# A change to a kernel

A Trainium2 kernel in raw Bass for eight cores. Each change is traced through the code before it is run; then its result is given, and at the end why.

## The inputs

From the reference program:

~~~python
D_MODEL = 1024
BATCH = 8
SEQ = 4096
DEPTH = 1
HEAD_DIM = 64
DIL_PAIRS = ((128, 1), (512, 4), (2048, 16))
DIL_HEADS_PER_GROUP = 4
DIL_HEADS = DIL_HEADS_PER_GROUP * len(DIL_PAIRS)
DIL_WIDTH = DIL_HEADS * HEAD_DIM
DIL_OUT = DIL_HEADS_PER_GROUP * HEAD_DIM
DIL_QBLOCK = 64
NA_HEADS = 8
NA_WIDTH = NA_HEADS * HEAD_DIM
GRID_W = 64
NA_KH_MAX = 8
NA_KW = 16
NA_QC = 16
NA_KC = NA_QC + NA_KW
N_EXPERTS = 16
EC_CAPACITY_FACTOR = 2
EXPERT_FF = 1024
ROPE_THETA = 10000.0
EPS = 1e-6
SPLIT_SIZES = (DIL_WIDTH, DIL_WIDTH, DIL_WIDTH, NA_WIDTH, NA_WIDTH, NA_WIDTH, D_MODEL, D_MODEL)
IN_COLS = sum(SPLIT_SIZES)
SPLIT_POINTS = tuple(sum(SPLIT_SIZES[:i + 1]) for i in range(len(SPLIT_SIZES) - 1))
def setup_inputs(seed: int = 0) -> dict:
    key = jax.random.key(seed)
    ks = jax.random.split(key, 16)
    f32 = jnp.float32
    def nrm(k, shape, scale):
        return jax.random.normal(k, shape, f32) * scale
    def gain(k, shape):
        return 1.0 + 0.05 * jax.random.normal(k, shape, f32)
    L = DEPTH
    return {
        'x': nrm(ks[0], (BATCH, SEQ, D_MODEL), 1.0),
        'norm1_g': gain(ks[1], (L, D_MODEL)),
        'w_in': nrm(ks[2], (L, D_MODEL, IN_COLS), D_MODEL ** -0.5),
        'dil_q_norm_g': gain(ks[3], (L, HEAD_DIM)),
        'dil_k_norm_g': gain(ks[4], (L, HEAD_DIM)),
        'na_q_norm_g': gain(ks[5], (L, HEAD_DIM)),
        'na_k_norm_g': gain(ks[6], (L, HEAD_DIM)),
        'na_rpb': nrm(ks[7], (L, NA_HEADS, 2 * NA_KH_MAX - 1, 2 * NA_KW - 1), 0.1),
        'w_dil_branch': nrm(ks[8], (L, DIL_OUT, D_MODEL), DIL_OUT ** -0.5),
        'w_na_branch': nrm(ks[9], (L, NA_WIDTH, D_MODEL), NA_WIDTH ** -0.5),
        'w_out': nrm(ks[10], (L, D_MODEL, D_MODEL), D_MODEL ** -0.5),
        'norm2_g': gain(ks[11], (L, D_MODEL)),
        'w_router': nrm(ks[12], (L, D_MODEL, N_EXPERTS), D_MODEL ** -0.5),
        'w_gate': nrm(ks[13], (L, N_EXPERTS, D_MODEL, EXPERT_FF), D_MODEL ** -0.5),
        'w_up': nrm(ks[14], (L, N_EXPERTS, D_MODEL, EXPERT_FF), D_MODEL ** -0.5),
        'w_down': nrm(ks[15], (L, N_EXPERTS, EXPERT_FF, D_MODEL), EXPERT_FF ** -0.5),
    }
~~~

## The kernel

This version passes the check below. Parts that the changes do not touch are left out, as marked.

~~~python
import itertools
import numpy as np
from contextlib import ExitStack
import concourse.bass as bass
import concourse.mybir as mybir
from concourse.bass_utils import run_bass_kernel_spmd
F32 = mybir.dt.float32
BF16 = mybir.dt.bfloat16
I32 = mybir.dt.int32
U32 = mybir.dt.uint32
AF = mybir.ActivationFunctionType
ALU = mybir.AluOpType
AX = mybir.AxisListType
S = 4096
D = 1024
# ... lines 16 to 31 left out
NA_ECOLS = _o
C_IDENT, C_BONES, C_RMAT, C_ONES, C_TRIU = 0, 128, 256, 384, 512
# ... lines 34 to 41 left out
def host_consts():
# ... lines 43 to 56 left out
    q2 = np.arange(512)[None, :] % 256
# ... lines 58 to 73 left out
    cosT = np.tile(cos, (4, 1))
    sinT = np.tile(sin, (4, 1))
    negm = np.zeros((128, NA_ECOLS), np.float32)
# ... lines 77 to 100 left out
CW = 256
PRE = [1, 2, 3, 4, 6, 7, 9, 10, 12, 14]
def build_program():
    nc = bass.Bass("TRN2", target_bir_lowering=False)
    def din(name, shape, dt=F32):
        return nc.dram_tensor(name, list(shape), dt, kind="ExternalInput").ap()
    def dscr(name, shape, dt):
        return nc.dram_tensor(name, list(shape), dt, kind="Internal").ap()
# ... lines 109 to 112 left out
    g2_d = din("g2rep", [128, D])
# ... lines 114 to 116 left out
    negm_d = din("negm", [128, NA_ECOLS])
# ... lines 118 to 120 left out
    wo_d = din("w_out", [D, D])
    wr_d = din("w_router", [D, 32])
# ... lines 123 to 127 left out
    sgT_d = dscr("sgT", [2048, S], BF16)
    v_d = dscr("vtok", [S, 1280], BF16)
    h2_d = dscr("h2", [S, D], BF16)
    wcv_d = dscr("wcv", [len(PRE), 3, 128, 8, D], BF16)
    uid = [0]
    def sbuf(es, name, shape, dtype):
        uid[0] += 1
        return es.enter_context(nc.sbuf_tensor("sb%d_%s" % (uid[0], name), list(shape), dtype))
    def psum(es, name, shape, dtype):
        uid[0] += 1
        return es.enter_context(nc.psum_tensor("ps%d_%s" % (uid[0], name), list(shape), dtype))
    def sring(es, name, n, shape, dtype):
        return [sbuf(es, "%s%d" % (name, i), shape, dtype) for i in range(n)]
# ... lines 141 to 146 stand in the diff
            return [sem("%s%d" % (name, i)) for i in range(n)]
        cst = sbuf(es, "cst", [128, C_TOTAL], F32)
        cstb = sbuf(es, "cstb", [128, C_IOTA], BF16)
# ... lines 150 to 154 left out
        ident_b = cstb[:, C_IDENT:C_IDENT + 128]
# ... lines 156 to 172 left out
        N_CONV = 24 * len(PRE)
        conv_at = iter(range(N_CONV))
        def convert_next(e, n):
# ... lines 176 to 206 stand in the diff
        a_ln = sem("a_ln")
        a_rr = sem("a_rr")
        a_xn = sem("a_xn")
# ... lines 210 to 212 left out
        w_ld = sems("w_ld", 4)
        b_mm = sem("b_mm")
        b_vact = sem("b_vact")
        b_vdve = sem("b_vdve")
        b_sig = sem("b_sig")
        b_sq = sem("b_sq")
        b_ms = sem("b_ms")
        b_ln = sem("b_ln")
        b_rstd = sem("b_rstd")
        b_nrm = sem("b_nrm")
        b_rot = sem("b_rot")
        b_t1 = sem("b_t1")
        b_t2 = sem("b_t2")
        b_add = sem("b_add")
        stg_st = sems("stg_st", NSTG)
        vst_st = sems("vst_st", NVST)
        chunks = []
        for (nm, c0, wd) in W_SEGS:
# ... lines 231 to 233 left out
        for tb in range(8):
# ... lines 235 to 237 left out
        NB1 = len(itemsB)
        for ci, (nm, col0, off) in enumerate(chunks):
# ... lines 240 to 249 left out
        NB = len(itemsB)
        first_of = {}
        chunk_end = {}
        for (n, ci, kd, a, b) in itemsB:
            first_of.setdefault(ci, n)
            chunk_end[ci] = n + 1
        nv_act, nv_dve, ng, nq, nd, nst, nvs, npair = {}, {}, {}, {}, {}, {}, {}, {}
        c_va = c_vd = c_g = c_q = c_d = c_vs = c_pair = 0
        c_st = [0] * NSTG
        for (n, ci, kd, a, b) in itemsB:
# ... lines 260 to 266 left out
            if kd == 'g':
                c_g += 1
            if kd in 'nd':
                c_q += 1
            if kd == 'd':
                c_d += 1
            if kd != 'v':
                npair[n] = c_pair
                if b % 2 == 0:
                    c_st[c_pair % NSTG] += 1
                nst[n] = c_st[c_pair % NSTG]
# ... lines 278 to 283 stand in the diff
            return vst[v_slot(n, j) % NVST][:, j % 4, :]
        def v_free(e, n, j):
            k = v_slot(n, j)
            if k > NVST:
                e.wait_ge(vst_st[k % NVST], 16 * ((k - 1) // NVST))
        def stage(n, tb):
            return stg[npair[n] % NSTG][:, (tb % 2) * 512:(tb % 2) * 512 + 512]
        def stg_free(e, n, tb):
            if tb % 2 == 0 and nst[n] > 1:
                e.wait_ge(stg_st[npair[n] % NSTG], 16 * (nst[n] - 1))
        def psA_free(e, n):
            _, ci, kd, a, b = itemsB[n]
            if kd == 'v' and a % 2 == 0:
                e.wait_ge(b_vact, nv_act[n])
            elif kd == 'v':
                e.wait_ge(b_vdve, nv_dve[n])
            elif kd == 'g':
                e.wait_ge(b_sig, ng[n])
            else:
                e.wait_ge(b_nrm, nq[n])
        def load_wchunk(e, ci):
            nm, col0, off = chunks[ci]
            if ci >= 4:
                e.wait_ge(b_mm, chunk_end[ci - 4])
            e.dma_start(out=wbf[ci % 4][:],
                        in_=win_d[:, col0:col0 + CW].rearrange("(c p) n -> p c n", p=128)).then_inc(w_ld[ci % 4], 16)
        def load_x(e, t):
            if t >= 6:
                e.wait_ge(a_xn, t - 5)
            e.dma_start(out=xt[t % 6][:], in_=x_d[t * 128:(t + 1) * 128, :]).then_inc(a_xld[t % 6], 16)
        def A_norm_act(e, t):
# ... lines 315 to 318 left out
            e.activation(out=junk[:], in_=xt[k][:], func=AF.Square, accum_out=ss[k][:]).then_inc(a_ss, 1)
# ... lines 320 to 322 left out
            e.activation(out=ll[k][:], in_=ss[k][:], func=AF.Ln, scale=1.0 / D, bias=EPS).then_inc(a_ln, 1)
# ... lines 324 to 337 left out
        def B_v_sp(e, n, j):
            nm, col0, off = chunks[itemsB[n][1]]
# ... lines 340 to 481 left out
        def B_dve(e):
            e.wait_ge(cs_ld, 32)
            for i in range(NB1, NB + 3):
# ... lines 485 to 488 left out
                if NB1 <= i - 1 < NB:
                    n, ci, kd, j, tb = itemsB[i - 1]
                    if kd in 'nd':
# ... lines 492 to 502 left out
                        if chunks[ci][0] == 'kn':
                            a_ = psA[n % 4][:].rearrange("p (a m j) -> p m a j", a=8, m=4)
                            r_ = rstd[q % 2][:].rearrange("p (a m j) -> p m a j", a=8, m=4)
                            for m in range(4):
                                ins = e.scalar_tensor_tensor(out=dst[:, m * 128:(m + 1) * 128].rearrange("p (a j) -> p a j", j=16),
                                                             in0=a_[:, m], scalar=gcol, in1=r_[:, m], op0=ALU.mult, op1=ALU.mult)
                            ins.then_inc(b_nrm, 1)
                        else:
                            e.scalar_tensor_tensor(out=dst, in0=psA[n % 4][:], scalar=gcol, in1=rstd[q % 2][:],
                                                   op0=ALU.mult, op1=ALU.mult).then_inc(b_nrm, 1)
                if NB1 <= i - 3 < NB:
                    n, ci, kd, j, tb = itemsB[i - 3]
                    if kd == 'd':
# ... lines 516 to 519 left out
                        e.tensor_tensor(out=t2[d % 2][:], in0=rotps[d % 2][:], in1=sinT[:, tb * 512:(tb + 1) * 512],
                                        op=ALU.mult).then_inc(b_t2, 1)
                        e.wait_ge(b_t2, d)
                        e.wait_ge(b_t1, d)
                        stg_free(e, n, tb)
                        e.tensor_tensor(out=stage(n, tb), in0=t1[d % 2][:], in1=t2[d % 2][:], op=ALU.add).then_inc(b_add, 1)
        def B_pool(e):
            e.wait_ge(cs_ld, 32)
            for i in range(NB1, NB + 3):
# ... lines 529 to 532 left out
                if NB1 <= i - 3 < NB:
                    n, ci, kd, j, tb = itemsB[i - 3]
                    if kd == 'd':
                        d = nd[n]
                        e.wait_ge(b_nrm, nq[n])
                        if d > 2:
                            e.wait_ge(b_add, d - 2)
                        e.tensor_tensor(out=t1[d % 2][:], in0=qnb[d % 4][:], in1=cosT[:, tb * 512:(tb + 1) * 512],
                                        op=ALU.mult).then_inc(b_t1, 1)
                    if n % 2 == 0:
                        e.wait_ge(b_mm, n + 1)
                        convert_next(e, 1)
        def B_sp(e):
            for i in range(NB1, NB + 3):
# ... lines 547 to 552 stand in the diff
                        e.wait_ge(b_sig, ng[n])
                        B_store(e, n, sgT_d, SG_ROW[nm] + off + j * 128, tb)
                if NB1 <= i - 1 < NB:
                    n, ci, kd, j, tb = itemsB[i - 1]
                    nm, col0, off = chunks[ci]
                    if kd == 'n' and tb % 2 == 1:
                        e.wait_ge(b_nrm, nq[n])
                        B_store(e, n, qkT_d, QK_ROW[nm] + off + j * 128, tb)
                if NB1 <= i - 3 < NB:
                    n, ci, kd, j, tb = itemsB[i - 3]
                    nm, col0, off = chunks[ci]
                    if kd == 'd' and tb % 2 == 1:
                        e.wait_ge(b_add, nd[n])
                        B_store(e, n, qkT_d, QK_ROW[nm] + off + j * 128, tb)
# ... lines 567 to 590 stand in the diff
        esC.close()
        ones64 = cstb[:, C_ONES:C_ONES + 64]
        qd_ld = sems("qd_ld", 2)
        vg_ld = sems("vg_ld", 2)
        c_s = sem("c_s")
        c_exp = sem("c_exp")
        c_win = sem("c_win")
        c_y = sem("c_y")
        c_d = sem("c_d")
        c_ln = sem("c_ln")
        c_rd = sem("c_rd")
        c_yT = sem("c_yT")
        pairs = [(g, hp) for g in range(3) for hp in range(2)]
        itemsC = [(pi, r, jj) for pi, (g, hp) in enumerate(pairs) for r in range(GD[g]) for jj in range(S // GD[g] // 256)]
        NC_ = len(itemsC)
        end_c = {pi: max(n for n in range(NC_) if itemsC[n][0] == pi) + 1 for pi in range(6)}
        NWIN = 8 * 6
# ... lines 608 to 611 left out
        def c_pieces(n):
# ... lines 613 to 615 left out
            for a in range(2):
                j = 2 * jj + a
                lo, seen, hi = max(0, 128 * j - 64), (128 * j + 64 if j else 0), min(L, 128 * j + 192)
                for f, t in ((lo, seen), (seen, hi)):
                    while f < t:
                        t1 = min(t, (f // 512 + 1) * 512)
# ... lines 622 to 630 left out
        def C_load_V(e, g):
            d = GD[g]
            nblk = S // d // 128
            for r in range(d):
                e.dma_start(out=Vg[g % 2][:, r * nblk:(r + 1) * nblk, :],
                            in_=v_d[:, g * 256:(g + 1) * 256].rearrange("(j p r) c -> r p j c", p=128, r=d)[r]).then_inc(vg_ld[g % 2], 16)
        def C_load_pair(e, pi):
            g, hp = pairs[pi]
            k_ = pi % 2
            row = (4 * g + 2 * hp) * 64
            if pi >= 2:
# ... lines 642 to 651 stand in the diff
            C_load_pair(e, 3)
            e.wait_ge(c_win, 16)
# ... lines 654 to 661 stand in the diff
                    pi, r, jj = itemsC[i]
                    g, hp = pairs[pi]
                    d = GD[g]
                    k_ = pi % 2
                    L = S // d
                    if i == 0 or itemsC[i - 1][0] != pi:
                        e.wait_ge(qd_ld[k_], 32 * (pi // 2 + 1))
                    if i >= 2:
                        e.wait_ge(c_exp, i - 1)
                    sp_ = sps[i % 2]
                    q3 = qD[k_][:].rearrange("p (u r) -> p r u", r=d)
# ... lines 673 to 687 left out
                    ins.then_inc(c_s, 1)
                n = i - 1
                if n >= 0:
                    pi, r, jj = itemsC[n]
                    g, hp = pairs[pi]
# ... lines 693 to 695 left out
                    e.wait_ge(c_exp, n + 1)
                    for k, (a, f, w, win, o) in enumerate(c_pieces(n)):
                        first, last = c_first[win] == (n, k), c_last[win] == (n, k)
                        if first and win >= 2:
                            e.wait_ge(c_y, win - 1)
                            e.wait_ge(c_d, win - 1)
                        for bank, is_den in ((yo[win % 2], False), (do[win % 2], True)):
                            for s_ in range(2):
# ... lines 704 to 706 left out
                                ins = e.matmul(bank[ps_, o:o + w], lhsT=lhsT, rhs=pt[n % 3][:, s_, f:f + w], start=first, stop=last)
                        if last:
                            ins.then_inc(c_win, 1)
# ... lines 710 to 714 left out
            if g == 1:
                return buf.rearrange("p (u r) -> p r u", r=d)[:, w // 2, (w % 2) * 512:(w % 2) * 512 + 512]
            return buf.rearrange("p (u r) -> p r u", r=d)[:, 2 * w:2 * w + 2, :]
# ... lines 718 to 724 stand in the diff
                    f, t = c_cols(i)
                    e.wait_ge(c_s, i + 1)
                    e.activation(out=pt[i % 3][:, :, f:t], in_=sps[i % 2][:, :, f:t], func=AF.Exp, scale=0.125).then_inc(c_exp, 1)
                while nw < NWIN and c_last[nw][0] <= i - 2:
                    if nw >= 32:
                        z = nw - 32
                        e.wait_ge(c_d, nw + 1)
                        if z:
                            e.wait_ge(c_rd, z)
                        e.activation(out=lnd[:], in_=dsum[nw % 2][:], func=AF.Ln).then_inc(c_ln, 1)
                        e.wait_ge(c_ln, z + 1)
                        if z >= 2:
                            e.wait_ge(c_yT, z - 1)
                        e.activation(out=rdC[nw % 2][:], in_=lnd[:], func=AF.Exp, scale=-1.0).then_inc(c_rd, 1)
# ... lines 739 to 744 stand in the diff
                    e.wait_ge(c_win, w + 1)
                    ya, da = c_tokens(yacc[hp][:], w), c_tokens(dacc[hp][:], w)
                    yp, dp = c_like(yo[w % 2][:], w), c_like(do[w % 2][:], w)
                    if g == 0:
                        e.tensor_copy(out=da, in_=dp).then_inc(c_d, 1)
                        e.tensor_copy(out=ya, in_=yp).then_inc(c_y, 1)
                    elif g == 1:
                        e.wait_ge(c_d, 8 * hp + 8)
                        e.wait_ge(c_y, 8 * hp + 8)
                        e.tensor_tensor(out=da, in0=dp, in1=da, op=ALU.add).then_inc(c_d, 1)
                        e.tensor_tensor(out=ya, in0=yp, in1=ya, op=ALU.add).then_inc(c_y, 1)
                    else:
                        e.wait_ge(c_d, 16 + 8 * hp + 8)
                        e.wait_ge(c_y, 16 + 8 * hp + 8)
# ... lines 759 to 761 left out
                        e.tensor_tensor(out=c_like(dsum[w % 2][:], w), in0=dp, in1=da, op=ALU.add).then_inc(c_d, 1)
                        e.tensor_tensor(out=c_like(ysum[w % 2][:], w), in0=yp, in1=ya, op=ALU.add).then_inc(c_y, 1)
                z = w - 1 - 32
                if z >= 0:
                    g, hp = pairs[(w - 1) // 8]
                    e.wait_ge(c_rd, z + 1)
                    e.wait_ge(c_y, w)
# ... lines 769 to 799 stand in the diff
        d_eh = sem("d_eh")
        d_s = sem("d_s")
        d_exp = sem("d_exp")
        d_blk = sem("d_blk")
        d_ln = sem("d_ln")
# ... lines 805 to 812 left out
        def na_high(i):
            return (4, 8, 0) if i == 0 else ((7, 8, 0) if i < 7 else (7, 4, 0))
        def D_load_pair(e, hp):
# ... lines 816 to 847 stand in the diff
            ncol, c0 = NA_NCOL[m], NA_COL0[m]
            if first and blk >= 2:
                e.wait_ge(d_att, blk - 1)
            seen = NA_COL0[m - 1] + NA_NCOL[m - 1] - c0 if fresh and m else 0
            spans = [(0, seen), (seen, ncol)] if seen else [(0, ncol)]
            for is_den in (False, True):
                bank = (db if is_den else yb)[blk % 2]
                for (f, t) in spans:
# ... lines 856 to 868 stand in the diff
                    hp, i, m = G // 32, (G % 32) // 4, G % 4
                    k_ = hp % 2
                    if G % 32 == 0:
                        e.wait_ge(d_eh, 2 * hp + 2)
                        e.wait_ge(q2_ld[k_], 32 * (hp // 2 + 1))
# ... lines 874 to 878 left out
                    q3 = q2[k_][:].rearrange("p (r c) -> p r c", c=64)
# ... lines 880 to 884 left out
                    for s_ in range(2):
                        for hf in range(2):
                            ps_ = slice(64 * hf, 64 * hf + 64)
                            ins = e.matmul(sp_[ps_, s_, 0:w], lhsT=ident8[:, 64 * hf:64 * hf + 64],
                                           rhs=Eh[(2 * hp + s_) % 4][:, vo:vo + w], start=False, stop=True)
                    ins.then_inc(d_s, 1)
                n = G - 5
                if n >= 0:
                    hp, i, m = n // 32, (n % 32) // 4, n % 4
                    D_pv(e, n, na_high(i), hp * 9 + i + 1, fresh=True, first=(m == 0), last=(m == 3 and i == 7))
                n = G - 1
# ... lines 896 to 910 stand in the diff
                    i, m = (G % 32) // 4, G % 4
                    w = NA_NROW[i] * NA_NCOL[m]
                    e.wait_ge(d_s, G + 1)
                    e.activation(out=ptn[G % 6][:, :, 0:w], in_=spn[G % 2][:, :, 0:w], func=AF.Exp, scale=0.125).then_inc(d_exp, 1)
                n = G - 5
                if n >= 0 and n % 4 == 0 and (n % 32) // 4 >= 1:
                    B = (n // 32) * 9 + (n % 32) // 4
                    e.wait_ge(d_blk, B + 1)
                    if na:
                        e.wait_ge(d_ra, na)
                    e.activation(out=lnb_[:], in_=db[B % 2][:, 4:8, :], func=AF.Ln).then_inc(d_ln, 1)
                    na += 1
                    e.wait_ge(d_ln, na)
                    if B >= 2:
# ... lines 925 to 932 stand in the diff
                nr = 4 if b in (0, 8) else 8
                t0 = 0 if b == 0 else (8 * b - 4) * 64
                e.wait_ge(d_blk, B + 1)
# ... lines 936 to 940 left out
                e.reciprocal(out=rdn[B % 2][:, 0:256], in_=db[B % 2][:, 0:4, :]).then_inc(d_rd, 1)
                e.wait_ge(d_rd, B + 1)
                if nr == 8:
# ... lines 944 to 975 stand in the diff
        xt2_ld = sems("xt2_ld", 2)
        out_st = sems("out_st", 2)
        h2_st = sems("h2_st", 2)
        e_br = sem("e_br")
        e_m = sem("e_m")
# ... lines 981 to 995 left out
        def tile_at(u, off):
            t = (u - off) // 4
            return t if (u - off) % 4 == 0 and 0 <= t < NT else None
# ... lines 999 to 1008 stand in the diff
                    e.wait_ge(e_h2b, t + 1)
                    e.dma_start(out=h2_d[t * 128:(t + 1) * 128, :], in_=h2b[t % 2][:]).then_inc(h2_st[t % 2], 16)
                t = tile_at(u, 21)
                if t is not None:
                    e.wait_ge(e_x1, 2 * t + 2)
                    e.dma_start(out=out_d[t * 128:(t + 1) * 128, :], in_=x1[t % 2][:]).then_inc(out_st[t % 2], 16)
                t = tile_at(u, 16)
                if t is not None:
                    if t >= 2:
                        e.wait_ge(e_x1, 2 * t - 2)
# ... lines 1019 to 1026 stand in the diff
                    tb, j = q // 16, q % 16
                    ob, hf = j // 2, j % 2
                    e.wait_ge(e_m, 2 * (q + 1))
                    if tb >= 2 and j == 0:
                        e.wait_ge(e_px, 8 * (tb - 1))
                    e.tensor_tensor(out=mT[tb % 2][:, ob, hf * 256:(hf + 1) * 256], in0=m1[q % 2][:], in1=m2[q % 2][:],
                                    op=ALU.add).then_inc(e_mT, 1)
        def E_dve(e):
            e.wait_ge(d_att, NBLK)
            e.wait_ge(wr_ld, 32)
            for u in range(NU):
                t = tile_at(u, 24)
                if t is not None:
                    k_ = t % 3
                    e.wait_ge(e_rs, t + 1)
                    e.reciprocal(out=rr2[k_][:], in_=rs2[k_][:]).then_inc(e_rr, 1)
# ... lines 1043 to 1046 left out
                    e.scalar_tensor_tensor(out=h2f[t % 2][:], in0=x1[t % 2][:], scalar=rr2[k_][:, 0:1], in1=g2r[:],
                                           op0=ALU.mult, op1=ALU.mult).then_inc(e_h2f, 1)
                t = tile_at(u, 21)
                if t is not None:
# ... lines 1051 to 1055 left out
                    for ch in range(2):
                        csl = slice(ch * 512, (ch + 1) * 512)
                        e.wait_ge(e_px, 2 * t + ch + 1)
                        e.tensor_tensor(out=x1[t % 2][:, csl], in0=psX[ch][:], in1=xt2[t % 2][:, csl], op=ALU.add).then_inc(e_x1, 1)
                q = half_at(u, 1)
                if q is not None:
# ... lines 1062 to 1065 left out
                    e.wait_ge(sg_ld[tb % 2], 16 * (tb // 2 + 1))
# ... lines 1067 to 1072 left out
        def E_pe(e):
# ... lines 1074 to 1076 left out
            for u in range(NU):
# ... lines 1078 to 1103 left out
                if t is not None:
                    tb, a = t // 4, t % 4
                    if t == 0:
                        e.wait_ge(wo_ld, 128)
# ... lines 1108 to 1116 left out
                if q is not None:
# ... lines 1118 to 1122 left out
                    if q >= 2:
                        e.wait_ge(e_m, 2 * (q - 1))
                    for c in range(2):
                        e.matmul(bk[:, 0:256], lhsT=PA[:, c, osl], rhs=yAT[:, c, tsl], start=(c == 0), stop=(c == 1))
                    for c in range(4):
                        ins = e.matmul(bk[:, 256:512], lhsT=PB[:, c, osl], rhs=attnT[:, c, tsl], start=(c == 0), stop=(c == 3))
# ... lines 1129 to 1141 stand in the diff
                    e.wait_ge(e_lT, t + 1)
                    if t >= 2:
                        e.wait_ge(e_lg, t - 1)
                    e.copy(out=lS[t % 2][:], in_=lTp[:, 0:128]).then_inc(e_lS, 1)
                t = tile_at(u, 28)
                if t is not None:
                    for hf in range(2):
# ... lines 1149 to 1151 left out
                        e.copy(out=h2T[t % 2][:, hf * 4:hf * 4 + 4, :], in_=tpF[hf][:]).then_inc(e_h2T, 1)
                t = tile_at(u, 26)
                if t is not None:
# ... lines 1155 to 1157 left out
                    e.copy(out=h2b[t % 2][:], in_=h2f[t % 2][:]).then_inc(e_h2b, 1)
                t = tile_at(u, 22)
                if t is not None:
# ... lines 1161 to 1164 left out
                    e.activation(out=junk2[:], in_=x1[t % 2][:], func=AF.Square, accum_out=ss2[k_][:]).then_inc(e_ss, 1)
                    e.wait_ge(e_ss, t + 1)
                    if t >= 3:
# ... lines 1168 to 1174 stand in the diff
                e.wait_ge(out_st[k], 16 * 16)
                e.wait_ge(h2_st[k], 16 * 16)
        esG = ExitStack()
        wgu = sring(esG, "wgu", 4, [128, 8, D], BF16)
        wdn = sring(esG, "wdn", 2, [128, 8, D], BF16)
# ... lines 1180 to 1232 left out
        def F_dve(e):
            nv = [0]
            def step(ins):
# ... lines 1236 to 1621 left out
def kernel(x, norm1_g, w_in, dil_q_norm_g, dil_k_norm_g, na_q_norm_g, na_k_norm_g, na_rpb,
           w_dil_branch, w_na_branch, w_out, norm2_g, w_router, w_gate, w_up, w_down):
    x = np.asarray(x, np.float32)
    consts, cosT, sinT, negm, dri, dci = host_consts()
# ... lines 1626 to 1631 left out
    shared = dict(w_in=f(w_in[0]), g1=g1, gv=gv, g2rep=g2rep, consts=consts, cosT=cosT, sinT=sinT,
                  negm=negm, nabias=nabias, w_dil_branch=f(w_dil_branch[0]), w_na_branch=f(w_na_branch[0]),
# ... lines 1634 to 1644 left out
~~~

## The check

Each version is built for the chip and then run in the instruction-level simulator with its race detector on. The run must end, and the outputs must be finite and agree with the reference within bounds. A version can fail by a data race, a semaphore race, a deadlock, NaN or inf, wrong values, a read of memory that it has not written, or a refusal by the build. The simulator fills memory that was never written with NaN and refuses most reads of bytes that still belong to an earlier tile. The race detector takes semaphore waits and drains, with what follows from them, as order. Queue order serves between TensorE's matmuls and transposes, except in the row-tile case below; on another engine it does not order a compute instruction's write after an earlier compute instruction's read, whatever the distance. It also counts as data races, when nothing orders them, two engines on one PSUM bank and 32-partition quadrant, reads included; two matmuls from different row tiles of one tiling mode into one bank and quadrant; and two Pool instructions in which different Q7 cores both read or both write the same 16 partitions, the cores being counted from each operand's start partition. A wait on an engine's compute instruction covers its earlier compute instructions. Most reads of SBUF or PSUM bytes last written under another tensor's name are refused, padding included.

## Change 1, to the kernel above

~~~diff
--- before.py
+++ after.py
@@ -141,6 +141,13 @@
     def pring(es, name, n, shape, dtype):
         return [psum(es, "%s%d" % (name, i), shape, dtype) for i in range(n)]
     with ExitStack() as es:
+        def place(off, name, shape, dtype):
+            with ExitStack() as t:
+                if off:
+                    sbuf(t, "gap", [128, off // 2], BF16)
+                return sbuf(t, name, shape, dtype)
+        def places(off, step, name, n, shape, dtype):
+            return [place(off + step * i, "%s%d" % (name, i), shape, dtype) for i in range(n)]
         def sem(name):
             return es.enter_context(nc.semaphore(name))
         def sems(name, n):
@@ -176,31 +183,32 @@
             for k in itertools.islice(conv_at, n):
                 convert(e, k)
         NSTG, NVST = 8, 8
+        KB = 1024
+        cosT = place(16 * KB, "cosT", [128, S], F32)
+        sinT = place(48 * KB, "sinT", [128, S], F32)
+        wbf = places(0, 4 * KB, "wbf", 4, [128, 8, CW], BF16)
+        vst = places(32 * KB, 2 * KB, "vst", NVST, [128, 4, CW], BF16)
+        hT = place(64 * KB, "hT", [128, 8, S], BF16)
+        stg = places(128 * KB, 2 * KB, "stg", NSTG, [128, 1024], BF16)
+        xt = places(144 * KB, 4 * KB, "xt", 6, [128, D], F32)
+        xn = places(168 * KB, 2 * KB, "xn", 3, [128, D], BF16)
+        junk = place(174 * KB, "junk", [128, D], BF16)
+        ss = places(176 * KB, 32, "ss", 6, [128, 1], F32)
+        ll = places(176 * KB + 192, 32, "ll", 6, [128, 1], F32)
+        rr = places(176 * KB + 384, 32, "rr", 6, [128, 1], F32)
+        sqb = places(144 * KB, KB, "sqb", 3, [128, 512], BF16)
+        lnb = places(147 * KB, 2 * KB, "lnb", 2, [128, 512], F32)
+        rstd = places(151 * KB, 2 * KB, "rstd", 2, [128, 512], F32)
+        qnb = places(155 * KB, KB, "qnb", 4, [128, 512], BF16)
+        t1 = places(159 * KB, 2 * KB, "t1", 2, [128, 512], F32)
+        t2 = places(163 * KB, 2 * KB, "t2", 2, [128, 512], F32)
         esB = ExitStack()
-        hT = sbuf(esB, "hT", [128, 8, S], BF16)
-        cosT = sbuf(esB, "cosT", [128, S], F32)
-        sinT = sbuf(esB, "sinT", [128, S], F32)
-        wbf = sring(esB, "wbf", 4, [128, 8, CW], BF16)
-        vst = sring(esB, "vst", NVST, [128, 4, CW], BF16)
         psA = pring(esB, "psA", 4, [128, 512], F32)
         esA = ExitStack()
-        xt = sring(esA, "xt", 6, [128, D], F32)
-        junk = sbuf(esA, "junk", [128, D], BF16)
-        ss = sring(esA, "ss", 6, [128, 1], F32)
-        ll = sring(esA, "ll", 6, [128, 1], F32)
-        rr = sring(esA, "rr", 6, [128, 1], F32)
-        xn = sring(esA, "xn", 3, [128, D], BF16)
         tp = pring(esA, "tp", 2, [128, 8, 128], BF16)
         esA.close()
         msps = pring(esB, "msps", 2, [128, 512], F32)
         rotps = pring(esB, "rotps", 2, [128, 512], F32)
-        sqb = sring(esB, "sqb", 3, [128, 512], BF16)
-        lnb = sring(esB, "lnb", 2, [128, 512], F32)
-        rstd = sring(esB, "rstd", 2, [128, 512], F32)
-        qnb = sring(esB, "qnb", 4, [128, 512], BF16)
-        t1 = sring(esB, "t1", 2, [128, 512], F32)
-        t2 = sring(esB, "t2", 2, [128, 512], F32)
-        stg = sring(esB, "stg", NSTG, [128, 1024], BF16)
         esB.close()
         a_xld = sems("a_xld", 6)
         a_ss = sem("a_ss")
@@ -278,6 +286,8 @@
                 if b % 2 == 1:
                     c_pair += 1
             nv_act[n], nv_dve[n], ng[n], nq[n], nd[n], nvs[n] = c_va, c_vd, c_g, c_q, c_d, c_vs
+            if kd == 'd':
+                c_st_d = list(c_st)
         def v_slot(n, j):
             return nvs[n] if j % 4 == 3 else nvs[n] + 1
         def v_stage(n, j):
@@ -547,6 +557,8 @@
                 if i < NB:
                     n, ci, kd, j, tb = itemsB[i]
                     nm, col0, off = chunks[ci]
+                    if nm == 'ga' and off == 0 and n == first_of[ci]:
+                        C_early(e)
                     if kd == 'v' and j % 4 == 3:
                         B_v_sp(e, n, j)
                     elif kd == 'g' and tb % 2 == 1:
@@ -567,24 +579,34 @@
         def B_store(e, n, dst, r0, tb):
             k = npair[n] % NSTG
             e.dma_start(out=dst[r0:r0 + 128, (tb - 1) * 512:(tb + 1) * 512], in_=stg[k][:]).then_inc(stg_st[k], 16)
+        def B_read(e):
+            e.wait_ge(b_sig, c_g)
+            e.wait_ge(b_nrm, c_q)
+            e.wait_ge(b_ln, c_q)
+            e.wait_ge(b_t2, nd[NB - 1])
+            e.wait_ge(b_vact, c_va)
+            e.wait_ge(b_vdve, c_vd)
         def B_done(e):
             for k in range(NSTG):
                 e.wait_ge(stg_st[k], 16 * c_st[k])
             for k in range(NVST):
                 e.wait_ge(vst_st[k], 16 * ((c_vs + NVST - 1 - (k - 1) % NVST) // NVST))
-        esCE = ExitStack()
-        yAT = sbuf(esCE, "yAT", [128, 2, S], BF16)
+        yAT = place(0, "yAT", [128, 2, S], BF16)
+        qD = places(16 * KB, 16 * KB, "qD", 2, [128, S], BF16)
+        kD = places(24 * KB, 16 * KB, "kD", 2, [128, S], BF16)
+        Vg = places(48 * KB, 16 * KB, "Vg", 2, [128, 32, 256], BF16)
+        O_EH = 80 * KB + 8288
+        O_C = O_EH + 2 * 8288
+        yacc = places(O_C, 16 * KB, "yacc", 2, [128, S], F32)
+        dacc = places(O_C + 32 * KB, 16 * KB, "dacc", 2, [128, S], F32)
+        ysum = places(O_C + 64 * KB, 2 * KB, "ysum", 2, [128, 512], F32)
+        dsum = places(O_C + 68 * KB, 2 * KB, "dsum", 2, [128, 512], F32)
+        rdC = places(O_C + 72 * KB, 2 * KB, "rdC", 2, [128, 512], F32)
+        ident8 = place(O_C + 76 * KB, "ident8", [128, 128], BF16)
+        O_PT = O_C + 76 * KB + 256
+        lnd = place(O_PT, "lndC", [128, 512], F32)
+        pt = places(O_PT + 2 * KB, 2 * KB, "pt", 3, [128, 2, 512], BF16)
         esC = ExitStack()
-        qD = sring(esC, "qD", 2, [128, S], BF16)
-        kD = sring(esC, "kD", 2, [128, S], BF16)
-        Vg = sring(esC, "Vg", 2, [128, 32, 256], BF16)
-        yacc = sring(esC, "yacc", 2, [128, S], F32)
-        dacc = sring(esC, "dacc", 2, [128, S], F32)
-        pt = sring(esC, "pt", 3, [128, 2, 512], BF16)
-        ysum = sring(esC, "ysum", 2, [128, 512], F32)
-        dsum = sring(esC, "dsum", 2, [128, 512], F32)
-        lnd = sbuf(esC, "lndC", [128, 512], F32)
-        rdC = sring(esC, "rdC", 2, [128, 512], F32)
         sps = pring(esC, "sps", 2, [128, 2, 512], F32)
         yo = pring(esC, "yo", 2, [128, 512], F32)
         do = pring(esC, "do", 2, [128, 512], F32)
@@ -642,10 +664,17 @@
                 e.wait_ge(c_s, end_c[pi - 2])
             e.dma_start(out=qD[k_][:], in_=qkT_d[row:row + 128, :]).then_inc(qd_ld[k_], 16)
             e.dma_start(out=kD[k_][:], in_=qkT_d[768 + row:768 + row + 128, :]).then_inc(qd_ld[k_], 16)
+        def C_early(e):
+            e.wait_ge(b_t1, nd[NB - 1])
+            e.wait_ge(b_t2, nd[NB - 1])
+            for k in range(NSTG):
+                e.wait_ge(stg_st[k], 16 * c_st_d[k])
+            for k in range(NVST):
+                e.wait_ge(vst_st[k], 16 * ((NB1 // 4 + NVST - 1 - (k - 1) % NVST) // NVST))
+            C_load_pair(e, 0)
+            C_load_V(e, 0)
         def C_sp(e):
             B_done(e)
-            C_load_pair(e, 0)
-            C_load_V(e, 0)
             C_load_pair(e, 1)
             C_load_V(e, 1)
             C_load_pair(e, 2)
@@ -654,8 +683,12 @@
             C_load_V(e, 2)
             C_load_pair(e, 4)
             C_load_pair(e, 5)
+            D_load_V(e, 0)
+            D_load_pair(e, 0)
+            D_load_pair(e, 1)
+            D_load_V(e, 1)
         def C_pe(e):
-            B_done(e)
+            B_read(e)
             e.wait_ge(cstb_rdy, 2)
             for i in range(NC_ + 1):
                 if i < NC_:
@@ -718,7 +751,6 @@
         def c_like(ap, win):
             return ap.rearrange("p (r u) -> p r u", r=2) if pairs[win // 8][0] == 2 else ap
         def C_act(e):
-            B_done(e)
             nw = 0
             for i in range(NC_ + 4):
                 if i < NC_:
@@ -739,6 +771,7 @@
                     nw += 1
         def C_dve(e):
             B_done(e)
+            e.tensor_scalar(out=ident8[:], in0=ident_b, scalar1=8.0, scalar2=None, op0=ALU.mult).then_inc(d_id8, 1)
             for w in range(NWIN + 1):
                 if w < NWIN:
                     g, hp = pairs[w // 8]
@@ -769,31 +802,36 @@
                     e.tensor_tensor(out=c_tokens(yAT[:, hp, :], w - 1), in0=c_like(ysum[(w - 1) % 2][:], w - 1),
                                     in1=c_like(rdC[(w - 1) % 2][:], w - 1), op=ALU.mult).then_inc(c_yT, 1)
         def C_pool(e):
+            e.wait_ge(b_mm, NB)
+            e.dma_start(out=negm[:], in_=negm_d).then_inc(nm_ld, 16)
+            for h in range(2):
+                D_load_bias(e, h)
             for w in range(40):
                 e.wait_ge(c_win, w + 4)
                 convert_next(e, 1)
+                if w == 15:
+                    e.wait_ge(nm_ld, 16)
+                    D_bias(e, 0)
+                    D_bias(e, 1)
         def C_done(e):
             e.wait_ge(c_yT, 16)
-        esDE = ExitStack()
-        attnT = sbuf(esDE, "attnT", [128, 4, S], BF16)
-        PA = sbuf(esDE, "PA", [128, 2, D], BF16)
-        PB = sbuf(esDE, "PB", [128, 4, D], BF16)
+        q2, k2 = qD, kD
+        negm = place(80 * KB, "negm", [128, NA_ECOLS], BF16)
+        Eh = places(O_EH, 8288, "Eh", 4, [128, NA_ECOLS], BF16)
+        O_D = O_EH + 4 * 8288
+        attnT = place(O_D, "attnT", [128, 4, S], BF16)
+        PA = place(O_D + 32 * KB, "PA", [128, 2, D], BF16)
+        PB = place(O_D + 36 * KB, "PB", [128, 4, D], BF16)
+        rdn = places(O_D + 44 * KB, 2 * KB, "rdn", 2, [128, 512], F32)
+        lnb_ = place(O_D + 48 * KB, "lnb_", [128, 256], F32)
+        ptn = places(O_PT, 1888, "ptn", 6, [128, 2, 465], BF16)
         esD = ExitStack()
-        q2 = sring(esD, "q2", 2, [128, S], BF16)
-        k2 = sring(esD, "k2", 2, [128, S], BF16)
-        Vn = sbuf(esD, "Vn", [128, 32, 512], BF16)
-        negm = sbuf(esD, "negm", [128, NA_ECOLS], BF16)
-        Eh = sring(esD, "Eh", 4, [128, NA_ECOLS], BF16)
-        ptn = sring(esD, "ptn", 6, [128, 2, 465], BF16)
-        rdn = sring(esD, "rdn", 2, [128, 512], F32)
-        lnb_ = sbuf(esD, "lnb_", [128, 256], F32)
-        ident8 = sbuf(esD, "ident8", [128, 128], BF16)
         spn = pring(esD, "spn", 2, [128, 2, 512], F32)
         yb = pring(esD, "yb", 2, [128, 8, 64], F32)
         db = pring(esD, "db", 2, [128, 8, 64], F32)
         esD.close()
         nm_ld = sem("nm_ld")
-        vn_ld = sem("vn_ld")
+        vn_ld = sems("vn_ld", 2)
         q2_ld = sems("q2_ld", 2)
         nb_ld = sems("nb_ld", 4)
         d_id8 = sem("d_id8")
@@ -816,32 +854,48 @@
             k_ = hp % 2
             if hp >= 2:
                 e.wait_ge(d_s, 32 * (hp - 1))
+            else:
+                e.wait_ge(c_s, end_c[4 + hp])
             e.dma_start(out=q2[k_][:], in_=qkT_d[1536 + hp * 128:1536 + hp * 128 + 128, :]).then_inc(q2_ld[k_], 16)
             e.dma_start(out=k2[k_][:], in_=qkT_d[2048 + hp * 128:2048 + hp * 128 + 128, :]).then_inc(q2_ld[k_], 16)
+        def D_load_V(e, half):
+            e.wait_ge(c_win, 32 if half == 0 else NWIN)
+            for m in range(4):
+                for a in range(8):
+                    e.dma_start(out=Vg[1 - half][a * 16:(a + 1) * 16, :, :].rearrange("j (i m) c -> j m i c", m=4)[:, m],
+                                in_=v_d[:, 768 + half * 256:768 + half * 256 + 256].rearrange("(i a m j) c -> a m j i c", a=8, m=4, j=16)[a, m]).then_inc(vn_ld[half], 16)
         def D_sp(e):
             C_done(e)
-            for hp in range(4):
-                D_load_pair(e, hp)
+            e.dma_start(out=wr[:], in_=wr_d.rearrange("(c p) e -> p c e", p=128)).then_inc(wr_ld, 16)
+            e.dma_start(out=g2r[:], in_=g2_d).then_inc(wr_ld, 16)
+            D_load_pair(e, 2)
+            D_load_pair(e, 3)
+            for tb in range(2):
+                e.wait_ge(d_s, 32 * (3 + tb))
+                load_gates(e, tb)
         def D_load_bias(e, h):
             if h >= 4:
                 e.wait_ge(d_s, 32 * (h // 2 - 1))
             e.dma_start(out=Eh[h % 4][:], in_=nabias_d[h]).then_inc(nb_ld[h % 4], 16)
+        def D_bias(e, h):
+            e.wait_ge(nb_ld[h % 4], 16 * (h // 4 + 1))
+            e.tensor_tensor(out=Eh[h % 4][:], in0=Eh[h % 4][:], in1=negm[:], op=ALU.add).then_inc(d_eh, 1)
         def D_pool(e):
             C_done(e)
-            e.dma_start(out=negm[:], in_=negm_d).then_inc(nm_ld, 16)
-            for h in range(4):
+            for h in range(2, 4):
                 D_load_bias(e, h)
             e.dma_start(out=PA[:], in_=wa_d.rearrange("(c p) n -> p c n", p=128)).then_inc(br_ld, 16)
             e.dma_start(out=PB[:], in_=wb_d.rearrange("(c p) n -> p c n", p=128)).then_inc(br_ld, 16)
-            e.wait_ge(nm_ld, 16)
-            for h in range(8):
+            for h in range(2, 8):
                 if h >= 4:
                     D_load_bias(e, h)
-                e.wait_ge(nb_ld[h % 4], 16 * (h // 4 + 1))
-                e.tensor_tensor(out=Eh[h % 4][:], in0=Eh[h % 4][:], in1=negm[:], op=ALU.add).then_inc(d_eh, 1)
+                D_bias(e, h)
                 if h >= 3:
                     convert_next(e, 6)
             convert_next(e, N_CONV)
+            e.wait_ge(d_blk, 18)
+            for c in range(8):
+                e.dma_start(out=WO[:, c, :], in_=wo_d[c * 128:(c + 1) * 128, :]).then_inc(wo_ld, 16)
         def D_pv(e, n, part, blk, fresh, first, last):
             hp, i, m = n // 32, (n % 32) // 4, n % 4
             r0, nr, br = part
@@ -856,13 +910,13 @@
                     for s_ in range(2):
                         ps_ = slice(64 * s_, 64 * s_ + 64)
                         h = 2 * hp + s_
-                        lhsT = ones64 if is_den else Vn[:, i * 4 + m, h * 64:(h + 1) * 64]
+                        lhsT = ones64 if is_den else Vg[1 - hp // 2][:, i * 4 + m, (h % 4) * 64:(h % 4 + 1) * 64]
                         p3 = ptn[n % 6][:, s_, r0 * ncol:(r0 + nr) * ncol].rearrange("p (r c) -> p r c", c=ncol)
                         ins = e.matmul(bank[ps_, br:br + nr, c0 + f:c0 + t], lhsT=lhsT, rhs=p3[:, :, f:t], start=first, stop=last and t == ncol)
             if last:
                 ins.then_inc(d_blk, 1)
         def D_pe(e):
-            C_done(e)
+            e.wait_ge(c_exp, NC_)
             e.wait_ge(d_id8, 1)
             for G in range(NGD + 5):
                 if G < NGD:
@@ -896,15 +950,14 @@
                 if 0 <= n < NGD:
                     hp, i, m = n // 32, (n % 32) // 4, n % 4
                     if n == 0:
-                        e.wait_ge(vn_ld, 16 * 32)
+                        e.wait_ge(c_y, NWIN)
+                        e.wait_ge(c_d, NWIN)
+                    if n % 64 == 0:
+                        e.wait_ge(vn_ld[n // 64], 16 * 32)
                     e.wait_ge(d_exp, n + 1)
                     D_pv(e, n, na_low(i), hp * 9 + i, fresh=(i == 0), first=(m == 0 and i == 0), last=(m == 3))
         def D_act(e):
-            C_done(e)
-            for m in range(4):
-                for a in range(8):
-                    e.dma_start(out=Vn[a * 16:(a + 1) * 16, :, :].rearrange("j (i m) c -> j m i c", m=4)[:, m],
-                                in_=v_d[:, 768:1280].rearrange("(i a m j) c -> a m j i c", a=8, m=4, j=16)[a, m]).then_inc(vn_ld, 16)
+            e.wait_ge(c_rd, 16)
             na = 0
             for G in range(NGD + 3):
                 if G < NGD:
@@ -925,8 +978,6 @@
                         e.wait_ge(d_att, B - 1)
                     e.activation(out=rdn[B % 2][:, 256:512], in_=lnb_[:], func=AF.Exp, scale=-1.0).then_inc(d_ra, 1)
         def D_dve(e):
-            C_done(e)
-            e.tensor_scalar(out=ident8[:], in0=ident_b, scalar1=8.0, scalar2=None, op0=ALU.mult).then_inc(d_id8, 1)
             na = 0
             for B in range(NBLK):
                 hp, b = B // 9, B % 9
@@ -944,32 +995,30 @@
                     e.wait_ge(d_ra, na)
                 e.tensor_tensor(out=attnT[:, hp, t0:t0 + nr * 64], in0=yb[B % 2][:, 0:nr, :].rearrange("p r c -> p (r c)"),
                                 in1=rdn[B % 2][:, 0:nr * 64], op=ALU.mult).then_inc(d_att, 1)
+        wr = place(O_D + 49 * KB, "wr", [128, 8, 32], F32)
+        g2r = place(O_D + 50 * KB, "g2r", [128, D], F32)
+        xt2 = places(O_D + 54 * KB, 4 * KB, "xt2", 2, [128, D], F32)
+        sg = places(16 * KB, 16 * KB, "sg", 2, [128, 16, 512], BF16)
+        mT = places(48 * KB, 8 * KB, "mT", 2, [128, 8, 512], BF16)
+        WO = place(64 * KB, "WO", [128, 8, D], BF16)
+        m1 = places(80 * KB, KB, "m1", 2, [128, 256], F32)
+        m2 = places(82 * KB, KB, "m2", 2, [128, 256], F32)
+        x1 = places(84 * KB, 4 * KB, "x1", 2, [128, D], F32)
+        junk2 = place(92 * KB, "junk2", [128, D], BF16)
+        h2f = places(94 * KB, 4 * KB, "h2f", 2, [128, D], F32)
+        h2b = places(102 * KB, 2 * KB, "h2b", 2, [128, D], BF16)
+        h2T = places(106 * KB, 4 * KB, "h2T", 2, [128, 8, 128], F32)
+        lS = places(114 * KB, KB // 2, "lS", 2, [128, 128], F32)
+        ss2 = places(115 * KB, 32, "ss2", 3, [128, 1], F32)
+        rs2 = places(115 * KB + 96, 32, "rs2", 3, [128, 1], F32)
+        rr2 = places(115 * KB + 192, 32, "rr2", 3, [128, 1], F32)
         esE = ExitStack()
-        WO = sbuf(esE, "WO", [128, 8, D], BF16)
-        wr = sbuf(esE, "wr", [128, 8, 32], F32)
-        g2r = sbuf(esE, "g2r", [128, D], F32)
-        sg = sring(esE, "sg", 2, [128, 16, 512], BF16)
         psE = pring(esE, "psE", 2, [128, 512], F32)
         psX = pring(esE, "psX", 2, [128, 512], F32)
         lgp = psum(esE, "lgp", [128, 512], F32)
         lTp = psum(esE, "lTp", [128, 512], F32)
-        lS = sring(esE, "lS", 2, [128, 128], F32)
-        m1 = sring(esE, "m1", 2, [128, 256], F32)
-        m2 = sring(esE, "m2", 2, [128, 256], F32)
-        mT = sring(esE, "mT", 2, [128, 8, 512], BF16)
-        xt2 = sring(esE, "xt2", 2, [128, D], F32)
-        x1 = sring(esE, "x1", 2, [128, D], F32)
-        junk2 = sbuf(esE, "junk2", [128, D], BF16)
-        ss2 = sring(esE, "ss2", 3, [128, 1], F32)
-        rs2 = sring(esE, "rs2", 3, [128, 1], F32)
-        rr2 = sring(esE, "rr2", 3, [128, 1], F32)
-        h2f = sring(esE, "h2f", 2, [128, D], F32)
-        h2b = sring(esE, "h2b", 2, [128, D], BF16)
         tpF = pring(esE, "tpF", 2, [128, 4, 128], F32)
-        h2T = sring(esE, "h2T", 2, [128, 8, 128], F32)
         esE.close()
-        esDE.close()
-        esCE.close()
         wr_ld = sem("wr_ld")
         wo_ld = sem("wo_ld")
         sg_ld = sems("sg_ld", 2)
@@ -999,10 +1048,13 @@
         def half_at(u, off):
             q = u - off
             return q if 0 <= q < 128 else None
+        def load_gates(e, tb):
+            if tb >= 2:
+                e.wait_ge(e_m, 32 * (tb - 1))
+            e.dma_start(out=sg[tb % 2][:],
+                        in_=sgT_d[:, tb * 512:(tb + 1) * 512].rearrange("(o p) t -> p o t", p=128)).then_inc(sg_ld[tb % 2], 16)
         def E_sp(e):
             e.wait_ge(d_att, NBLK)
-            e.dma_start(out=wr[:], in_=wr_d.rearrange("(c p) e -> p c e", p=128)).then_inc(wr_ld, 16)
-            e.dma_start(out=g2r[:], in_=g2_d).then_inc(wr_ld, 16)
             for u in range(NU):
                 t = tile_at(u, 26)
                 if t is not None:
@@ -1019,8 +1071,6 @@
                     e.dma_start(out=xt2[t % 2][:], in_=x_d[t * 128:(t + 1) * 128, :]).then_inc(xt2_ld[t % 2], 16)
         def E_pool(e):
             e.wait_ge(d_att, NBLK)
-            for c in range(8):
-                e.dma_start(out=WO[:, c, :], in_=wo_d[c * 128:(c + 1) * 128, :]).then_inc(wo_ld, 16)
             for u in range(NU):
                 q = half_at(u, 2)
                 if q is not None:
@@ -1129,13 +1179,6 @@
                     ins.then_inc(e_br, 1)
         def E_act(e):
             e.wait_ge(d_att, NBLK)
-            def load_gates(tb):
-                if tb >= 2:
-                    e.wait_ge(e_m, 32 * (tb - 1))
-                e.dma_start(out=sg[tb % 2][:],
-                            in_=sgT_d[:, tb * 512:(tb + 1) * 512].rearrange("(o p) t -> p o t", p=128)).then_inc(sg_ld[tb % 2], 16)
-            load_gates(0)
-            load_gates(1)
             for u in range(NU):
                 t = tile_at(u, 31)
                 if t is not None:
@@ -1168,7 +1211,7 @@
                         e.wait_ge(e_rr, t - 2)
                     e.activation(out=rs2[k_][:], in_=ss2[k_][:], func=AF.Sqrt, scale=1.0 / D, bias=EPS).then_inc(e_rs, 1)
                 if u % 16 == 2 and 2 <= (u - 2) // 16 + 1 < 8:
-                    load_gates((u - 2) // 16 + 1)
+                    load_gates(e, (u - 2) // 16 + 1)
         def E_done(e):
             e.wait_ge(e_lgc, 1)
             for k in range(2):
~~~

### Trace

1. Hunks in order.
- `place`/`places`: fixed offsets over a temporary gap; many names share bytes.
- Phase A/B: `cosT` 16K, `sinT` 48K, `wbf` 0, `vst` 32K, `hT` 64K, `stg` 128K, `xt` and others 144K to 177K. PSUM rings keep their order.
- `c_st_d`: store counts at the last 'd' item. `C_early` is called in `B_sp`.
- `B_read` is new. C buffers are placed: `yAT`, `qD`, `kD`, `Vg`, `yacc`, `dacc`, `ysum`, `dsum`, `rdC`, `ident8`, `lnd`, `pt`.
- `C_sp`: pair 0 and V 0 move out; D loads are appended. `C_pe` uses `B_read`; `C_act` loses `B_done`; `ident8` moves to `C_dve`.
- `C_pool`: `negm`, biases 0 and 1. D buffers are placed; `vn_ld` becomes two semaphores; `Vn` becomes `Vg`.
- `D_sp`: router, gain and gate loads. `D_pool`: `WO` after `d_blk` 18. `D_pe`, `D_act`, `D_dve` lose `C_done`. E buffers are placed; `load_gates` takes the engine.

2. Byte map. `O_EH` = 81920 + 8288 = 90208. `O_C` = `O_EH` + 16576 = 106784. `O_D` = `O_EH` + 33152 = 123360 = `O_C` + 16576. `O_PT` = 106784 + 77824 + 256 = 184864. The highest end is `ptn`, 184864 + 6·1888 = 196192. The constants below it have sizes in unseen lines, so the total cannot be formed.

3. Does A to B change any overlap order? Formerly `sqb`, `lnb`, `rstd`, `qnb`, `t1`, `t2` began where `xt` began, at the same relative offsets 0, 3K, 7K, 11K, 15K, 19K. They do so again at 144K, and `stg` now overlaps nothing of phase A. No new overlap arises.

4. `C_early` writes `qD[0]`, `kD[0]` (16K to 32K, old `cosT`) and `Vg[0]` (48K to 64K, old `sinT`). Pool reads `cosT` in the instruction that increments `b_t1`; VectorE reads `sinT` in the one that increments `b_t2`. Both are waited for in full. DRAM rows need the 'd' stores: `stg_st` at `16 * c_st_d[k]`. Could SP wait for a store it issues later? Such a store is issued at most three iterations after its item, so this hangs only if 'd' items sit right before 'ga' or after it. The order of `W_SEGS` is left out; this stays open.

5. `C_sp` loads pair 1 over `vst` and V 1 over `hT`. `B_done` covers all stores, and the last gate store waited on `b_sig`, thus on the last matmul. `D_load_V(0)` waits `c_win` 32, when group 1 is finished with `Vg[1]`; half 1 waits `NWIN`. Each half issues 32 DMAs, matching `16 * 32`. The head index `h % 4` with `1 - hp // 2` gives heads 0 to 3 from `Vg[1]`, 4 to 7 from `Vg[0]`. These agree.

6. `C_pe` with `B_read`: PSUM readers of the old banks are VectorE and ScalarE, counted by `b_sig`, `b_nrm`, `b_ln`, `b_t2`, `b_vact`, `b_vdve`. The Square reading `psA` precedes the `b_ln` instruction. Covered. `pt` and `lnd` lie above 184864, past phase B's end at 180800, so `C_act` needs no `B_done` for them.

7. `C_pool` writes `negm`, `Eh[0]`, `Eh[1]` over 81920 to 106784, old `hT`, after `b_mm` reaches `NB`. No C buffer lies there. `Eh[2]` and `Eh[3]` overlap `yacc` and are loaded after `C_done`. Sound.

8. `WO` at 64K replaces `Vg[1]` after `d_blk` 18. Block 17 closes at G = 68 from the high part, which is issued before the last piece of block 18's low part, so 18 means blocks 0 to 17. Gates: `d_s` 96 ends hp 2 on `q2[0]`, 128 ends hp 3 on `q2[1]`. Both close.

9. D phase without `C_done`. `D_pe` writes scores after `c_exp` `NC_`, and the old `yo`/`do` banks after `c_y` and `c_d` reach `NWIN`. `attnT` (123360 to 156128) covers `yacc`/`dacc`; VectorE reaches its first write through `d_blk`, which follows PE's wait on `c_y` and `c_d` 48. Good for `yacc` and `dacc`.

10. What about `ysum`? It starts at `O_C` + 65536 = 172320; `ysum[0]` ends at 174368. `lnb_` starts at `O_D` + 49152 = 172512 and ends at 173536: wholly inside `ysum[0]`. `rdn[1]` is 170464 to 172512, so its last 192 bytes lie in `ysum[0]` too.
Who last reads `ysum[0]`? In `C_dve` at w = 47 the order is `c_d` 48, `c_y` 48, then z = 14: the multiply reads `ysum[46 % 2]` = `ysum[0]` and increments `c_yT` to 15. At w = 48 window 47 reads `ysum[1]`, `c_yT` 16.

11. Who first writes `lnb_`? `D_act` at G = 9: n = 4, n % 4 = 0, i = 1, B = 1. It waits `d_blk` 2; `na` is 0 so no `d_ra` wait; then `e.activation(out=lnb_[:], ...)`. The `d_att` wait comes after this write and only for B at least 2.
Does any chain carry `c_yT` 15 to it?
- `c_rd` 16: the Exp for z = 15 waited `c_yT` 14 only, window 45. The Ln waited `c_d` 48, before the multiply in VectorE's order.
- `d_blk` 2: PE waited `c_exp`, `d_id8`, `c_y` 48, `c_d` 48, `vn_ld[0]`, `q2_ld[0]`, `d_eh` 2, `d_exp`. The first increments of `d_eh` come from `C_pool` at w = 15. The loads come from `C_sp`, before `D_sp`'s `C_done`. Blocks 0 and 1 skip the `d_att` wait, as it needs `blk >= 2`.
- A wait on `c_y` 48 covers VectorE's instructions before that add, not the multiply after it.
So VectorE's read of `ysum[0]` and ScalarE's write of `lnb_` have no order. The page on the architecture in the Trainium skill says engines run independently and unsynchronised access to one memory is a hazard. Lines 874 to 878 of `D_pe` are left out; no printed line supplies the edge.

12. Remaining: `wr` and `g2r` overlay `ysum`/`dsum` after `C_done` on SP, sound. `xt2[1]` overlays `ident8` and `ptn`; E starts after `d_att` `NBLK`, sound. `ptn` over `lnd` is covered by `c_rd` 16, and over `pt` by PE's `d_s`.

13. Weighing: the missing edge at `lnb_` exists on every schedule, as the removed `C_done` in `D_act` was the only wait on `c_yT` 16 there. Timing would probably keep the values right, yet the detector goes by semaphores. The possible hang in step 4 rests on unseen order and ranks below. Forecast: a data race between ScalarE's `lnb_` write and VectorE's `ysum[0]` read.

Verdict before the run: it fails with a data race (chance of passing: 7 in 100).

### Result

The version failed with a data race.

~~~text
RaceCondition: Single-core race (core 0)
WRITE(sb219_lnb_) without proper synchronization with prior op READ(sb171_ysum0) which is DVE instruction #674, but this WRITE is only synchronized with DVE instructions through #673.
Prior Instruction I-23541 : DVE TensorTensor out=[dt.bfloat16@sb149_yAT_set+4108:[[8192, 128], [1, 2], [16, 256]]] in=[dt.float32@sb171_ysum0_set:[[512, 128], [1, 512]], dt.float32@sb179_rdC0_set:[[512, 128], [1, 512]]] op=AluOpType.mult  update:S[c_yT]++1
Current Instruction I-19876 : ACT Activation out=[dt.float32@sb219_lnb__set:[[256, 128], [1, 256]]] in=[dt.float32@ps237_db1_set+256:[[512, 128], [1, 256]], 0, 1, 0] func=ActivationFunctionType.Ln  update:S[d_ln]++1
~~~

## Trying a fix

Steps 10 and 11 found this fault. DVE #674, the multiply that reads `sb171_ysum0`, raises `c_yT` to 15, while the ACT Ln writing `sb219_lnb_` is ordered only through #673, the add behind `c_y` 48. That Ln needs a wait on `c_yT`.

~~~diff
--- before.py
+++ after.py
@@ -972,4 +972,5 @@
                     if na:
                         e.wait_ge(d_ra, na)
+                    C_done(e)
                     e.activation(out=lnb_[:], in_=db[B % 2][:, 4:8, :], func=AF.Ln).then_inc(d_ln, 1)
                     na += 1
~~~

`c_yT` 16 covers both last multiplies, so the Ln follows the read of `ysum[0]`; the following Exp, whose columns of `rdn[1]` reach 192 bytes into it, follows too. `D_act` still starts its score activations before this wait. VectorE reaches 16 using only `c_rd` and `c_y` from phase C, so no cycle arises, and no byte moves. The risk left is a later overlap in phase E or in unprinted phase F code that this race hid. Chance of passing: 82 in 100.

The patched version passed the check.

The run confirms that `C_done(e)` before the Ln closes the race, and that the race had hidden no further fault that the check reports; the patched version was not run on a chip. It cures the fault, giving up an Ln that could precede the last multiplies. It waits for 16 where 15 would do. The top of `D_act` would serve too, holding its score activations. "using only `c_rd` and `c_y`" is false: `C_dve` also has `e.wait_ge(c_win, w + 1)`, `c_d` waits and `B_done(e)`.

## Why change 1 failed

The deciding rule, from the message and the check: a wait on an engine's compute instruction covers its compute instructions up to the one awaited, not a later one. In the passing kernel `C_done(e)` opened `D_act` and protected these lines. On a chip, the architecture page of the Trainium skill calls unsynchronised access a hazard; two blocks of PE work likely let the short multiply finish first, but nothing enforces it (not run).

The trace in hindsight. Steps 10 and 11 decided it: byte overlap, then each chain to the Ln traced and found to stop before the multiply. A label in step 6 is off: 180800 is the end of phase A's `rr`, while phase B's own buffers end with `t2` at 171008, and `pt` and `lnd` lie above both. Step 4 rested on the unseen `W_SEGS` order; the patched version keeps `C_early` and passes, so that hang does not occur in the simulator. Step 11 left unseen PE lines open; the message shows they supply no order that reaches the multiply. Step 10's 192-byte overlap of `rdn[1]` with `ysum[0]` is ScalarE's later write at B = 1, behind the same added wait in the patched version.

To carry over. When buffers of two phases are placed over each other and a phase-wide wait is removed, check for each first write whether its waits reach the old bytes' last reader, which may come just after the instruction that the remaining semaphores count.
